# Four-layer transformer forward pass mixing attention, convolutional feed-forward, MLA and retention

A Trainium2 kernel in raw Bass, and a series of changes to it. Each change is traced through the code, then its result is given.

`plan()` builds one list, `ORDER`, and every engine walks that list in order, executing the steps that concern it. SP loads weight pieces into a ring of five `raw` slots, ACT copies them to `w_hi`, DVE subtracts to form `w_lo` (rings of six), and PE multiplies the split operands into `acc` with three matmuls per product. Attention jobs pass through `scores`, `soft`, `pt`, `pv` and a transposing `turn` in the four banks of `job`, and are interleaved with the weight chunks by the `pending` queue. Counting semaphores such as `w_used`, `sc_ready`, `max_done` and `y_done` order the engines, and `BANK_BEFORE` names the earlier step whose release each bank of `job` must wait for.

## The inputs

The reference program's inputs, by name, type and shape:

~~~text
x: float32 [1, 256, 1024]
w_in: float32 [1, 1024, 3080]
b_forget: float32 [1, 8]
rel_bias: float32 [1, 8, 257]
w_out: float32 [1, 1024, 1024]
ln1_g: float32 [1, 1024]
ln1_b: float32 [1, 1024]
w_up: float32 [1, 1024, 5632]
conv_w: float32 [1, 3, 5632]
conv_b: float32 [1, 5632]
w_down: float32 [1, 2816, 1024]
ln2_g: float32 [1, 1024]
ln2_b: float32 [1, 1024]
positions_2: int32 [1, 256]
w_in_even_2: float32 [1, 1024, 7744]
q_norm_even_2: float32 [1, 256]
w_uq_even_2: float32 [1, 256, 1536]
kv_norm_even_2: float32 [1, 256]
w_ukv_even_2: float32 [1, 256, 2048]
w_out_even_2: float32 [1, 3072, 1024]
w_in_odd_2: float32 [1, 1024, 4096]
w_out_odd_2: float32 [1, 1024, 1024]
ln_g_2: float32 [2, 1024]
ln_b_2: float32 [2, 1024]
~~~

## The kernel

This version passes the check below. Parts that the changes do not touch are left out, as marked.

~~~python
from contextlib import ExitStack
import numpy as np
import concourse.bass as bass
from concourse import mybir
ALU = mybir.AluOpType
ACT = mybir.ActivationFunctionType
AX_X = mybir.AxisListType.X
F32 = mybir.dt.float32
F32R = mybir.dt.float32r
I32 = mybir.dt.int32
P = 128
S = 256
NT = S // P
D = 1024
KT = D // P
DFF = 2816
FT = DFF // P
PIECE = 1024
RING = 6
RAW = 5
AHEAD = 4
LATE = 4
NEG = -1e30
LN_EPS = 1e-5
RMS_EPS = 1e-6
ALPHA1 = 2.0 ** 0.25
ALPHA2 = 4.0 ** 0.25
HD = 64
SCALE_64 = HD ** -0.5
SCALE_MLA = 192 ** -0.5
MAGIC = 12582912.0
TWO_PI = 6.283185307179586
PI_HALF = 1.5707963267948966
PI_SAFE = 3.1415925
# ... lines 35 to 37 left out
QA, KA, VA, FA, QB, KB, VB = 0, 512, 1024, 1536, 1544, 2056, 2568
RQ, RK, RV, RG, MQ, MKV, MKR, MG = 0, 1024, 2048, 4096, 6144, 6400, 6656, 6720
def chunks():
    out = []
    def add(name, kind, n_units, src, tiles, who, evac, pick, **kw):
        out.append(dict(name=name, kind=kind, n=n_units, src=src, tiles=tiles, who=who, evac=evac, pick=pick, **kw))
    k8 = list(range(KT))
    def cols(c0, n):
        return list(range(c0, c0 + n))
    def feat(name, c0, s, half):
        add(f"{name}{half}", "F", 2, "X", k8, "act", ("copy_feat", name[0], s, half),
            ("w_in", None, cols(c0 + 256 * half, 256)))
# ... lines 50 to 68 left out
    def mla(half):
        add(f"mg{half}", "A", 4, "X", k8, "dve", ("gate", 0), ("w_in_even", None, cols(MG + 512 * half, 512)),
            after_job=16 + 4 * half)
        heads = range(4 * half, 4 * half + 4)
        add(f"mlaq{half}", "Q1", 2, "S", [20, 21], "dve", ("mla_q", half),
            ("w_uq_even", [0, 1], [c for h in heads for c in cols(192 * h, 128)]
             + [c for h in heads for c in cols(192 * h + 128, 64)]), after_job=16 + 4 * half)
        add(f"mlakv{half}", "Q2", 2, "S", [22, 23], "act", ("mla_kv", half),
            ("w_ukv_even", [0, 1], [c for h in heads for c in cols(256 * h, 128)]
             + [c for h in heads for c in cols(256 * h + 128, 128)]), after_job=16 + 4 * half)
    def ret_qk(pair):
        for name, c0 in (("k", RK), ("q", RQ)):
            add(f"r{name}{pair}", "A", 4, "X", k8, "dve", ("rope", name, 1 - pair, 256),
                ("w_in_even", None, [c0 + 256 * h + c for h in (2 * pair, 2 * pair + 1) for c in even_perm]),
                after_job=24 * pair)
    def ret_vg(r):
        s = 1 - r % 2
        add(f"rv{r}", "A", 4, "X", k8, "act", ("copy_tok", s), ("w_in_even", None, cols(RV + 512 * r, 512)),
            after_ret=max(r - 1, 0), after_job=24 if r == 1 else 0)
        add(f"rg{r}", "A", 4, "X", k8, "dve", ("gate", s), ("w_in_even", None, cols(RG + 512 * r, 512)),
            after_ret=max(r - 1, 0), after_job=24 if r == 1 else 0)
# ... lines 90 to 110 left out
    for c, ch in enumerate(out):
# ... lines 112 to 116 left out
        at = (at + w) % 4
        ch["u0"] = u
        u += ch["n"]
        if ch["who"] == "act":
# ... lines 121 to 125 left out
CH = chunks()
BY = {ch["name"]: i for i, ch in enumerate(CH)}
PIECES = [(c, i) for c, ch in enumerate(CH) for i in range(ch["n"])]
NU = len(PIECES)
def piece_size(u):
    c, i = PIECES[u]
    return 576 if CH[c]["kind"] == "C" else 512 if (CH[c]["kind"], i) == ("Q1", 1) else PIECE
JOBS = []
for h in range(8):
    JOBS.append(dict(kind="fox", s=0, h=h, needs=["vA", "f", f"kA{h // 4}", f"qA{h // 4}"]))
for h in range(8):
    JOBS.append(dict(kind="band", s=1, h=h, needs=["vB", f"kB{h // 4}", f"qB{h // 4}"]))
for h in range(8):
    JOBS.append(dict(kind="mla", s=0, h=h % 4, needs=[f"mlaq{h // 4}", f"mlakv{h // 4}", f"mg{h // 4}"]))
for h in range(16):
    JOBS.append(dict(kind="moba", s=1 - h // 8, h=h % 8, needs=[f"m{x}{h // 8}" for x in ("k", "q", "v", "gt")]))
for j, job in enumerate(JOBS):
    job["dv"] = 128 if job["kind"] == "mla" else 64
TJ = []
def new_t(src, dst, split, bank, needs, tiles=1):
    TJ.append(dict(src=src, dst=dst, split=split, bank=bank, needs=needs, tiles=tiles))
    return len(TJ) - 1
def plan():
    order, given, pending, deferred = [], set(), [], []
    state = dict(split=0, wait=0)
    def emit(step, *gives):
        order.append(step)
        given.update(gives)
    def background():
        if pending and pending[0][0] <= given:
            _, steps, gives = pending.pop(0)
            for st in steps:
                emit(st)
            given.update(gives)
    def require(names):
        while not names <= given:
            if deferred and not pending[0][0] <= given:
                flush_turns()
            need, steps, gives = pending.pop(0)
            assert need <= given, (names - given, need - given)
            for st in steps:
                emit(st)
            given.update(gives)
    def split_to(u):
        while state["split"] < min(u, NU):
            emit(("split", state["split"]))
            state["split"] += 1
    def flush_turns():
        while deferred:
            name = deferred.pop()
            rope_turns(name)
            given.add(name)
            state["wait"] = 0
    def evacuate(c):
        name, kind = CH[c]["name"], CH[c]["evac"][0]
        if kind in ("rope", "mla_q", "rms"):
            flush_turns()
        emit(("evac", c))
        if kind in ("rope", "mla_q"):
            deferred.append(name)
            state["wait"] = 4
        else:
            given.add(name)
    def run(name, rate, needs=lambda i: set(), before_last=()):
        c = BY[name]
        ch = CH[c]
        n = ch["n"]
        late = LATE if ch["kind"] == "B" else 0
        halves = [(i, part) for i in range(n - late) for part in (0, 1)]
        halves += [(i, part) for part in (0, 1) for i in range(n - late, n)]
        for x, (i, part) in enumerate(halves):
            u = ch["u0"] + i
            require(needs(i))
            if x == len(halves) - 1:
                for st in before_last:
                    emit(st)
            emit(("mm", u, part))
            if late and part == 0 and i == n - 1:
                emit(("norm_first", ch["evac"][1]))
            if late and i >= n - late and part == 0:
                split_to(ch["u0"] + n - late + AHEAD)
            elif part == 0 or late:
                split_to(u + AHEAD + 1)
            if deferred:
                state["wait"] -= 1
                if state["wait"] == 0:
                    flush_turns()
            if x == len(halves) - 1:
                evacuate(c)
            for _ in range(rate):
                background()
    def rope_turns(name):
        kind = CH[BY[name]]["evac"]
        if kind[0] == "rope":
            tiles, dst = 4, ("attn", kind[1], kind[2])
        else:
            tiles, dst = 2, ("qpe",)
        for i in range(0, tiles, 2):
            emit(("turn", new_t(("rot", i), dst + (i,), False, 3, BY[name], 2)))
    def attention(jobs):
        n = len(jobs)
        for i in range(n + 3):
            steps, need, gives = [], set(), set()
            if i >= 3:
                j = jobs[i - 3]
                job = JOBS[j]
                per = P // job["dv"]
                if (j + 1) % per == 0:
                    tile = (j % 16 if job["kind"] in ("fox", "band") else j - 16 if job["kind"] == "mla" else j - 24) // per
                    steps.append(("turn", new_t(("y", j), ("S", tile), True, 3, j)))
                    gives.add(f"{'L1' if j < 16 else 'L2' if j < 24 else 'L3'}y{tile}")
            if i < n:
                need = set(JOBS[jobs[i]]["needs"])
                steps += [("scores", jobs[i]), ("soft", jobs[i])]
            pending.append((need, steps, gives))
            steps = []
            if 1 <= i <= n:
                steps += [("pt", jobs[i - 1])]
            if 2 <= i <= n + 1:
                steps += [("pv", jobs[i - 2])]
            if steps:
                pending.append((set(), steps, set()))
    def retention(r):
        s = set([f"rk{r // 2}", f"rq{r // 2}"])
        pending.append((s, [("ret_s", r)], set()))
        pending.append((s | {f"rv{r}", f"rg{r}"}, [("ret_o", r)], set()))
        for i in (0, 2):
            t = new_t(("ry", r, i), ("S", 8 + 4 * r + i), True, 3, r, 2)
            pending.append((set(), [("turn", t)], {f"L2y{8 + 4 * r + i}", f"L2y{9 + 4 * r + i}"}))
    def turn_x(base):
        for t in range(NT):
            if base:
                emit(("norm_rest", base - 1, t))
            for q in range(2):
                emit(("turn", new_t(("x", t, q), ("X", t, q), True, 2 * t + q, base)))
    emit(("load", "start"))
    turn_x(0)
    split_to(AHEAD)
    for name in ("kA0", "qA0", "f"):
        run(name, 0)
    run("vA", 0)
    attention(range(0, 8))
    for name in ("kA1", "qA1", "kB0", "qB0"):
        run(name, 1)
    run("vB", 1)
    attention(range(8, 16))
    for name in ("kB1", "qB1"):
        run(name, 1)
    run("out1", 1, lambda i: {f"L1y{i}"}, [("load", "ln", 0)])
    turn_x(1)
    for j in range(FT + 2):
        if j < FT:
            run(f"up{j}", 0)
        if 1 <= j <= FT:
            emit(("gelu", j - 1))
        if j >= 2:
            emit(("h_split", j - 2))
    emit(("tables",))
    run("down", 0, before_last=[("load", "ln", 1)])
    turn_x(2)
    emit(("load", "even"))
    run("mqkv", 0)
    run("mg0", 0)
    emit(("turn", new_t(("kpe", 0), ("kpe", 0), False, 3, 0)))
    for i in (0, 2):
        emit(("turn", new_t(("mn", i), ("S", 20 + i), True, 3, 0, 2)))
    for name in ("mlaq0", "mlakv0"):
        run(name, 0)
    attention(range(16, 20))
    for name in ("rk0", "rq0"):
        run(name, 1)
    require({"L2y3"})
    run("mg1", 0)
    for name in ("mlaq1", "mlakv1"):
        run(name, 0)
    attention(range(20, 24))
    retention(0)
    run("rv0", 1)
    run("rg0", 1)
    retention(1)
    require({"L2y7"})
    for name in ("rv1", "rg1"):
        run(name, 1)
    for name in ("rk1", "rq1"):
        run(name, 1)
    retention(2)
    require({"L2y15"})
    for name in ("rv2", "rg2"):
        run(name, 1)
    retention(3)
    run("rv3", 1)
    require({"L2y19"})
    run("rg3", 1)
    run("out2", 1, lambda i: {f"L2y{i}"}, [("load", "ln", 2)])
    turn_x(3)
    for name in ("mk0", "mq0", "mv0", "mgt0"):
        run(name, 0)
    attention(range(24, 32))
    for name in ("mk1", "mq1", "mv1", "mgt1"):
        run(name, 1)
    attention(range(32, 40))
    run("out3", 1, lambda i: {f"L3y{i}"}, [("load", "ln", 3)])
    emit(("norm_rest", 3, 0))
    emit(("norm_rest", 3, 1))
    emit(("store",))
    assert not pending, pending
    return order
ORDER = plan()
assert [s[1] for s in ORDER if s[0] == "evac"] == list(range(len(CH)))
RANK = {n: i for i, n in enumerate(s[1] for s in ORDER if s[0] == "turn")}
SPLITS = [s[1] for s in ORDER if s[0] == "turn" and TJ[s[1]]["split"]]
SPLIT_RANK = {n: i for i, n in enumerate(SPLITS)}
BANKS = dict(scores=lambda n: [n % 2], pt=lambda n: [2], pv=lambda n: [3], turn=lambda n: [TJ[n]["bank"]],
             ret_s=lambda n: [0], ret_o=lambda n: [1, 2])
BANK_BEFORE = {}
_last = {}
for _s in ORDER:
    if _s[0] in BANKS:
        _banks = BANKS[_s[0]](_s[-1])
        BANK_BEFORE[_s] = sorted({_last[b] for b in _banks if b in _last})
        _last.update({b: _s for b in _banks})
FILLED = {}
_seen = {}
for _s in ORDER:
    if _s[0] == "turn":
        d = TJ[_s[1]]["dst"]
        if d[0] == "S":
            for _i in range(TJ[_s[1]]["tiles"]):
                _seen[("S", d[1] + _i)] = _s[1]
        elif d[0] == "X":
            _seen[d] = _s[1]
        else:
            _seen[d[:3] if d[0] == "attn" else d[:1]] = _s[1]
    elif _s[0] in ("mm", "scores", "ret_s"):
        FILLED[_s] = dict(_seen)
Y_TURN = {TJ[n]["src"][1]: n for n in RANK if TJ[n]["src"][0] == "y"}
_tiles = sorted(Y_TURN)
Y_SLOT = {j: i % 2 for i, j in enumerate(_tiles)}
Y_BEFORE = {}
for _i, _j in enumerate(_tiles):
    for _k in range(_j - P // JOBS[_j]["dv"] + 1, _j + 1):
        Y_SLOT[_k] = _i % 2
        if _i >= 2:
            Y_BEFORE[_k] = Y_TURN[_tiles[_i - 2]]
ROT_READ, _r = {}, None
for _s in ORDER:
    if _s[0] == "turn" and TJ[_s[1]]["src"][0] in ("rot", "mn", "kpe"):
        _r = _s[1]
    elif _s[0] == "evac":
        ROT_READ[_s[1]] = _r
RET_TURN = {r: max((n for n in RANK if TJ[n]["src"][:2] == ("ry", r)), key=RANK.get) for r in range(4)}
CONST = {}
_at = 0
for _name, _n in (("ident", P), ("causal", 3 * P), ("band", P), ("cumA", 4), ("cumB", 4),
                  ("inv64", 32), ("inv256", 128)):
    CONST[_name] = (_at, _at + _n)
    _at += _n
NCONST = _at
def constants():
    c = np.zeros((P, NCONST), np.float32)
    def put(name, a):
        c[:, CONST[name][0]:CONST[name][1]] = a
# ... lines 388 to 400 left out
def decay_table():
    g = 1.0 - 2.0 ** (-5.0 - np.arange(4, dtype=np.float64))
    d = np.arange(S)[None, :] - np.arange(P)[:, None]
    t = np.where(d[None] >= 0, g[:, None, None] ** np.maximum(d, 0)[None], 0.0) / 16.0
    return np.ascontiguousarray(t.transpose(1, 0, 2)).astype(np.float32)
def build(nc, t):
    with ExitStack() as ctx:
        def sb(name, shape, dt=F32):
            return ctx.enter_context(nc.sbuf_tensor(name, shape, dt))
        def sem(name):
            return ctx.enter_context(nc.semaphore(name))
# ... lines 412 to 415 left out
        X_lo = sb("X_lo", [P, KT, S], F32R)
        S_hi = sb("S_hi", [P, 24, S], F32R)
        S_lo = sb("S_lo", [P, 24, S], F32R)
        res = sb("res", [P, NT, D])
        decay = sb("decay", [P, 4, S])
        ryb = sb("ryb", [P, NT, 512])
        cst = sb("cst", [P, NCONST])
        qT = [sb(f"qT{s}", [P, 4, S]) for s in (0, 1)]
        kT = [sb(f"kT{s}", [P, 4, S]) for s in (0, 1)]
        vv = [sb(f"v{s}", [P, NT, 512]) for s in (0, 1)]
        gate = sb("gate", [P, 2, NT, 512])
        qpeT = sb("qpeT", [P, 2, S])
        kpeT = sb("kpeT", [P, 1, S])
        rot = sb("rot", [P, NT, 512])
        rtmp = sb("rtmp", [P, NT, 512])
        pr = sb("pr", [P, 2, 3 * P])
        ptb = sb("ptb", [P, 2, 3 * P])
        yb = sb("yb", [P, 2, NT, P])
        small = sb("small", [P, 96])
        tab64 = sb("tab64", [P, 2, NT, 32])
        tab256 = sb("tab256", [P, 2, NT, 128])
        cvp = sb("cvp", [P, 4, 2, FT])
        posi = sb("posi", [P, NT], I32)
        cumA = rot[:, 0, :].rearrange("p (g s) -> p g s", g=2)
        cumB = rot[:, 1, :].rearrange("p (g s) -> p g s", g=2)
        acc = ctx.enter_context(nc.psum_tensor("acc", [P, 4, 512], F32))
        job = ctx.enter_context(nc.psum_tensor("job", [P, 4, 512], F32))
        fox = rtmp[:, :, :].rearrange("p t (a s) -> p (t a) s", a=2)
        bias = gate[:, :, :, :].rearrange("p s t n -> p (s t n)").rearrange("p (h k) -> p h k", h=8)
        conv = [vv[b][:, 0, :].rearrange("p (i s) -> p i s", i=2) for b in (0, 1)]
        gel = [vv[b][:, 1, 0:256] for b in (0, 1)]
        hh = [vv[b][:, 1, 256:512] for b in (0, 1)]
        gb = gate[:, :, :, :].rearrange("p s t n -> p s (t n)")
        rgain = pr[:, :, :].rearrange("p b n -> p (b n)")[:, 0:512]
        ang = qT[0][:, 0:2, 0:160]
        turns = qT[0][:, 2:4, 0:160]
        wrap = qT[1][:, 0:2, 0:160]
        sin_arg = kT[0][:, 0:2, 0:160]
        cos_arg = kT[0][:, 2:4, 0:160]
        posf = small[:, 90:92]
        bforget = small[:, 80:81]
        neg_max = small[:, 0:4].rearrange("p (b t) -> p b t", b=2)
        rsum = small[:, 64:70].rearrange("p (b t) -> p b t", b=3)
        rinv = small[:, 8:10]
        rdbl = small[:, 10:12]
        stats = small[:, 12:36].rearrange("p (t q s) -> p t q s", t=2, q=2)
        mv = small[:, 36:40].rearrange("p (t a) -> p t a", t=2)
        rstd_in = small[:, 40:44]
        rstd = small[:, 44:48]
        half_neg = small[:, 48:52]
        ssq = small[:, 56:60]
        def const(name):
            a, b = CONST[name]
            return cst[:, a:b]
        ident = const("ident")
        landed = [sem(f"landed{i}") for i in range(RAW)]
        hi_done, lo_done, w_used = sem("hi_done"), sem("lo_done"), sem("w_used")
        evac_act, evac_dve = sem("evac_act"), sem("evac_dve")
        t_ready, t_hi, t_lo = sem("t_ready"), sem("t_hi"), sem("t_lo")
        sc_ready, max_done, exp_done = sem("sc_ready"), sem("max_done"), sem("exp_done")
        pt_ready, pt_copied, o_ready, y_done = sem("pt_ready"), sem("pt_copied"), sem("o_ready"), sem("y_done")
        const_in, ident_in, bias_in = sem("const_in"), sem("ident_in"), sem("bias_in")
        x_in = [sem(f"x_in{i}") for i in range(2 * NT)]
        pos_in, bf_in, conv_in = sem("pos_in"), sem("bf_in"), sem("conv_in")
        ln_g_in, ln_b_in, even_in, rg_in = sem("ln_g_in"), sem("ln_b_in"), sem("even_in"), sem("rg_in")
        first_done = sem("first_done")
        ang_done, sin_done, tab_done = sem("ang_done"), sem("sin_done"), sem("tab_done")
        z_ready, ln_ready = sem("z_ready"), sem("ln_ready")
        tap_act, tap_dve, gelu_done, h_done, h_hi, h_lo = (sem("tap_act"), sem("tap_dve"), sem("gelu_done"),
                                                           sem("h_done"), sem("h_hi"), sem("h_lo"))
        pow_done, x_ready = sem("pow_done"), sem("x_ready")
        pow_in = sem("pow_in")
        mn_ready = sem("mn_ready")
        sq_done = sem("sq_done")
        half_ready = sem("half_ready")
        th_done = sem("th_done")
        rot_prod, rot_ready = sem("rot_prod"), sem("rot_ready")
        rs_ready, rp_done, ro_ready, ry_done = sem("rs_ready"), sem("rp_done"), sem("ro_ready"), sem("ry_done")
        stored = sem("stored")
        qn_copied, kpe_prod = sem("qn_copied"), sem("kpe_prod")
        dve_chain, act_chain, pool_chain = sem("dve_chain"), sem("act_chain"), sem("pool_chain")
        block = ctx.enter_context(nc.Block())
        ROT = [c for c, ch in enumerate(CH) if ch["evac"][0] in ("rope", "rms", "mla_q")]
        ROPES = [c for c in ROT if CH[c]["evac"][0] != "rms"]
        GATE = [c for c, ch in enumerate(CH) if ch["evac"][0] == "gate"]
        POW = []
        for s_ in ORDER:
            if s_[0] == "norm_first":
                POW.append(("norm", s_[1], 0))
            elif s_[0] == "evac" and CH[s_[1]]["evac"][0] == "norm":
                POW.append(("norm", CH[s_[1]]["evac"][1], 1))
            elif s_[0] == "evac" and CH[s_[1]]["evac"][0] == "rms":
                POW.append(("rms",))
            elif s_[0] == "ret_o":
                POW.append(("ret", s_[1]))
        def chunk_waits(eng, c):
            for b in CH[c]["before"]:
                eng.wait_ge(evac_act if CH[b]["who"] == "act" else evac_dve, CH[b]["count"])
        def wait_chunk_evac(eng, name):
            ch = CH[BY[name]]
            eng.wait_ge(evac_act if ch["who"] == "act" else evac_dve, ch["count"])
        def after_waits(eng, ch):
            if ch.get("after_job"):
                eng.wait_ge(y_done, ch["after_job"])
            if ch.get("after_ret"):
                eng.wait_ge(ry_done, ch["after_ret"])
        def place(n):
            return job[:, TJ[n]["bank"], :]
        def bank_free(eng, step):
            for before in BANK_BEFORE[step]:
                kind, n = before[0], before[-1]
                if kind == "scores":
                    eng.wait_ge(max_done, n + 1)
                elif kind == "pt":
                    eng.wait_ge(pt_copied, n + 1)
                elif kind == "pv":
                    eng.wait_ge(y_done, n + 1)
                elif kind == "ret_s":
                    eng.wait_ge(rp_done, n + 1)
                elif kind == "ret_o":
                    eng.wait_ge(ry_done, n + 1)
                elif TJ[n]["split"]:
                    eng.wait_ge(t_lo, SPLIT_RANK[n] + 1)
                else:
                    eng.wait_ge(t_hi, RANK[n] + 1)
        @block.sync
        def _(sp):
            def load_piece(u):
                n = piece_size(u)
                if u >= RAW:
                    sp.wait_ge(lo_done, u - RAW + 1)
                sp.dma_start(raw[:, u % RAW, 0:n], t["w"][u, :, 0:n]).then_inc(landed[u % RAW], 16)
            for step in ORDER:
                if step == ("load", "start"):
                    sp.dma_start(ident, t["const"][:, 0:P]).then_inc(ident_in, 16)
                    for i in range(2 * NT):
                        tt, q = divmod(i, 2)
                        sp.dma_start(res[:, tt, q * 512:(q + 1) * 512],
                                     t["x"][0, tt * P:(tt + 1) * P, q * 512:(q + 1) * 512]).then_inc(x_in[i], 16)
                    for u in range(RAW):
                        load_piece(u)
                        if u == 2:
                            sp.dma_start(cst[:, P:], t["const"][:, P:]).then_inc(const_in, 16)
                            sp.dma_start(bforget, t["b_forget"]).then_inc(bf_in, 16)
                    sp.dma_start(bias[:, :, :], t["bias"]).then_inc(bias_in, 16)
                    sp.dma_start(posi[:], t["positions_2"]).then_inc(pos_in, 16)
                    sp.dma_start(cvp[:], t["conv"]).then_inc(conv_in, 16)
                    sp.dma_start(decay[:], t["decay"]).then_inc(even_in, 16)
                elif step[0] == "split":
                    if step[1] + RAW < NU:
                        load_piece(step[1] + RAW)
                elif step == ("store",):
                    for i in range(2 * NT):
                        tt, q = divmod(i, 2)
                        sp.wait_ge(x_ready, 2 * NT * 3 + i + 1)
                        sp.dma_start(t["out"][0, tt * P:(tt + 1) * P, q * 512:(q + 1) * 512],
                                     res[:, tt, q * 512:(q + 1) * 512]).then_inc(stored, 16)
            sp.wait_ge(stored, 16 * 2 * NT)
        @block.tensor
        def _(pe):
            def three(out, a_hi, a_lo, b_hi, b_lo, start, stop):
                nc.tensor.matmul(out, a_hi, b_hi, start=start, stop=False)
                nc.tensor.matmul(out, a_hi, b_lo, start=False, stop=False)
                return nc.tensor.matmul(out, a_lo, b_hi, start=False, stop=stop)
            def wait_operand(step, ch, keys):
                seen = FILLED[step]
                if ch["name"] == "down":
                    pe.wait_ge(h_lo, max(k[1] for k in keys) + 1)
                else:
                    pe.wait_ge(t_lo, max(SPLIT_RANK[seen[k]] for k in keys) + 1)
            def mm(step):
                u, part = step[1], step[2]
                c, i = PIECES[u]
                ch = CH[c]
                hi, lo = (X_hi, X_lo) if ch["src"] == "X" else (S_hi, S_lo)
                wh, wl = w_hi[:, u % RING, :], w_lo[:, u % RING, :]
                kind, b0, tiles = ch["kind"], ch["bank"], ch["tiles"]
                if i == 0 and part == 0:
                    chunk_waits(pe, c)
                if part == 0:
                    pe.wait_ge(lo_done, u + 1)
                last = None
                if kind == "F":
                    wait_operand(step, ch, [("X", tt, part) for tt in range(NT)])
                    for k in range(4 * part, 4 * part + 4):
                        w = slice(k * P, (k + 1) * P)
                        last = three(acc[:, b0, i * S:(i + 1) * S], wh[:, w], wl[:, w], hi[:, k, :], lo[:, k, :],
                                     k == 0, k == KT - 1)
                elif kind == "A":
                    x = 2 * i + part
                    k = tiles[x]
                    wait_operand(step, ch, [("X", tt, k // 4) for tt in range(NT)])
                    w = slice(part * 512, (part + 1) * 512)
                    for tt in range(NT):
                        last = three(acc[:, b0 + tt, :], hi[:, k, tt * P:(tt + 1) * P], lo[:, k, tt * P:(tt + 1) * P],
                                     wh[:, w], wl[:, w], x == 0, x == len(tiles) - 1)
                elif kind in ("B", "C"):
                    k, tt = tiles[i], part
                    wait_operand(step, ch, [("X", tt, k // 4)] if ch["src"] == "X" else [("S", k)])
                    n = 512 if kind == "B" else 288
                    for nn in range(2):
                        w = slice(nn * n, (nn + 1) * n)
                        last = three(acc[:, b0 + tt * 2 + nn, 0:n], hi[:, k, tt * P:(tt + 1) * P],
                                     lo[:, k, tt * P:(tt + 1) * P], wh[:, w], wl[:, w], i == 0, i == len(tiles) - 1)
                    if kind == "B" and part == 0 and i == ch["n"] - 1:
                        last.then_inc(first_done, 1)
                elif i == 0:
                    wait_operand(step, ch, [("S", k) for k in tiles])
                    for f in (2 * part, 2 * part + 1):
                        for x, k in enumerate(tiles):
                            w = slice(x * 512 + f * P, x * 512 + f * P + P)
                            last = three(acc[:, b0 + f // 2, (f % 2) * S:(f % 2 + 1) * S], wh[:, w], wl[:, w],
                                         hi[:, k, :], lo[:, k, :], x == 0, x == 1)
                else:
                    n = 256 if kind == "Q1" else 512
                    for x, k in enumerate(tiles):
                        w = slice(x * n, x * n + n)
                        last = three(acc[:, b0 + 2 + part, 0:n], hi[:, k, part * P:(part + 1) * P],
                                     lo[:, k, part * P:(part + 1) * P], wh[:, w], wl[:, w], x == 0, x == 1)
                if part == 1:
                    last.then_inc(w_used, 1)
            def scores(step):
                j = step[1]
                jb = JOBS[j]
                s, h = jb["s"], jb["h"]
                for name in jb["needs"]:
                    if CH[BY[name]]["evac"][0] not in ("gate", "rope", "forget"):
                        wait_chunk_evac(pe, name)
                bank_free(pe, step)
                out = job[:, j % 2, :]
                blocks = [(out[:, 0:P], 0, P), (out[:, P:3 * P], 1, S)]
                seen = FILLED[step]
                if jb["kind"] in ("mla", "moba"):
                    keys = [("qpe",), ("kpe",)] if jb["kind"] == "mla" else [("attn", "q", s), ("attn", "k", s)]
                    pe.wait_ge(t_hi, max(RANK[seen[k]] for k in keys) + 1)
                for dst, tt, nk in blocks:
                    q = slice(tt * P, (tt + 1) * P)
# ... lines 653 to 668 left out
            def pt(step):
                j = step[1]
                pe.wait_ge(exp_done, j + 1)
                bank_free(pe, step)
                for b in range(3):
                    last = nc.tensor.transpose(job[:, 2, b * P:(b + 1) * P], pr[:, j % 2, b * P:(b + 1) * P], ident)
                last.then_inc(pt_ready, 1)
            def pv(step):
                j = step[1]
                jb = JOBS[j]
                s, h, dv = jb["s"], jb["h"], jb["dv"]
                pe.wait_ge(pt_copied, j + 1)
                bank_free(pe, step)
                b = ptb[:, j % 2, :]
                v = slice(h * dv, (h + 1) * dv)
                nc.tensor.matmul(job[:, 3, 0:dv], b[:, 0:P], vv[s][:, 0, v], start=True, stop=True)
                nc.tensor.matmul(job[:, 3, P:P + dv], b[:, P:2 * P], vv[s][:, 0, v], start=True, stop=False)
                nc.tensor.matmul(job[:, 3, P:P + dv], b[:, 2 * P:3 * P], vv[s][:, 1, v], start=False, stop=True)\
                    .then_inc(o_ready, 1)
            def turn(step):
# ... lines 689 to 693 left out
                if kind == "x":
                    _, tt, q = tj["src"]
                    if tj["needs"] == 0:
                        pe.wait_ge(x_in[2 * tt + q], 16)
                        pe.wait_ge(ident_in, 16)
                    else:
                        pe.wait_ge(x_ready, 2 * NT * (tj["needs"] - 1) + 2 * tt + q + 1)
                    for i in range(4):
                        k = 4 * q + i
                        last = nc.tensor.transpose(out[:, i * P:(i + 1) * P], res[:, tt, k * P:(k + 1) * P], ident)
                else:
                    for tt in range(NT):
                        if kind == "rot":
                            pe.wait_ge(rot_ready, NT * ROT.index(tj["needs"]) + tt + 1)
                            src = rot[:, tt, tj["src"][1] * P:]
                        elif kind == "kpe":
# ... lines 710 to 737 left out
            def ret_o(step):
                r = step[1]
                s = 1 - r % 2
                wait_chunk_evac(pe, f"rv{r}")
                pe.wait_ge(rp_done, r + 1)
                bank_free(pe, step)
                b = ptb[:, r % 2, :]
                nc.tensor.matmul(job[:, 1, :], b[:, 0:P], vv[s][:, 0, :], start=True, stop=True)
                nc.tensor.matmul(job[:, 2, :], b[:, P:2 * P], vv[s][:, 0, :], start=True, stop=False)
                nc.tensor.matmul(job[:, 2, :], b[:, 2 * P:3 * P], vv[s][:, 1, :], start=False, stop=True)\
                    .then_inc(ro_ready, 1)
            for step in ORDER:
                if step[0] == "mm":
                    mm(step)
                elif step[0] == "scores":
                    scores(step)
                elif step[0] == "pt":
                    pt(step)
# ... lines 756 to 763 left out
        def wait_acc(eng, c):
            eng.wait_ge(w_used, CH[c]["u0"] + CH[c]["n"])
        def t_dest(n):
            tj = TJ[n]
# ... lines 768 to 783 left out
        def _(act):
            def split(u):
                n = piece_size(u)
                act.wait_ge(landed[u % RAW], 16 * (u // RAW + 1))
                if u >= RING:
                    act.wait_ge(w_used, u - RING + 1)
                nc.scalar.activation(w_hi[:, u % RING, 0:n], raw[:, u % RAW, 0:n], ACT.Copy).then_inc(hi_done, 1)
            def turn(n):
                hi, _, src = t_dest(n)
                act.wait_ge(t_ready, RANK[n] + 1)
                nc.scalar.activation(hi, src, ACT.Copy).then_inc(t_hi, 1)
            def evac(c):
# ... lines 796 to 832 left out
                elif kind == "conv":
# ... lines 834 to 842 left out
                    last.then_inc(tap_act, 1)
            def soft(j):
                act.wait_ge(max_done, j + 1)
                if j >= 3:
                    act.wait_ge(y_done, j - 2)
                b = j % 2
                nc.scalar.activation(pr[:, b, 0:P], pr[:, b, 0:P], ACT.Exp, bias=neg_max[:, b, 0:1],
                                     accum_out=rsum[:, j % 3, 0:1])
                nc.scalar.activation(pr[:, b, P:3 * P], pr[:, b, P:3 * P], ACT.Exp, bias=neg_max[:, b, 1:2],
                                     accum_out=rsum[:, j % 3, 1:2]).then_inc(exp_done, 1)
            def pt(j):
                act.wait_ge(pt_ready, j + 1)
                if j >= 2:
                    act.wait_ge(o_ready, j - 1)
                if j in (24, 25):
                    act.wait_ge(ro_ready, 4)
                nc.scalar.activation(ptb[:, j % 2, :], job[:, 2, 0:3 * P], ACT.Copy).then_inc(pt_copied, 1)
            def gelu(j):
                act.wait_ge(evac_dve, CH[BY[f"up{j}"]]["count"])
                nc.scalar.activation(gel[j % 2], conv[j % 2][:, 1, :], ACT.Gelu_apprx_tanh).then_inc(gelu_done, 1)
            def h_split(j):
                act.wait_ge(h_done, j + 1)
                nc.scalar.activation(S_hi[:, j, :], hh[j % 2], ACT.Copy).then_inc(h_hi, 1)
            for step in ORDER:
# ... lines 867 to 870 left out
                elif step[0] == "evac":
                    evac(step[1])
                elif step[0] == "soft":
                    soft(step[1])
                elif step[0] == "pt":
                    pt(step[1])
# ... lines 877 to 887 left out
        def _(dve):
            chained = [0]
            def link(ins):
                chained[0] += 1
                ins.then_inc(dve_chain, 1)
                dve.wait_ge(dve_chain, chained[0])
            def split(u):
                n = piece_size(u)
                dve.wait_ge(hi_done, u + 1)
                if u >= RING:
                    dve.wait_ge(w_used, u - RING + 1)
                nc.vector.tensor_tensor(w_lo[:, u % RING, 0:n], raw[:, u % RAW, 0:n],
                                        w_hi[:, u % RING, 0:n].bitcast(F32), ALU.subtract).then_inc(lo_done, 1)
            def turn(n):
                if TJ[n]["split"]:
                    hi, lo, src = t_dest(n)
                    dve.wait_ge(t_hi, RANK[n] + 1)
                    nc.vector.tensor_tensor(lo, src, hi.bitcast(F32), ALU.subtract).then_inc(t_lo, 1)
            def rope(c):
# ... lines 907 to 911 left out
                if r == 0:
                    dve.wait_ge(tab_done, 1)
                if ROT_READ[c] is not None and kind != "rms":
                    dve.wait_ge(t_ready, RANK[ROT_READ[c]] + 1)
                if r >= 1:
# ... lines 917 to 934 left out
            def evac(c):
# ... lines 936 to 981 left out
                elif kind == "conv":
# ... lines 983 to 991 left out
                    last.then_inc(evac_dve, 1)
            def soft(j):
                jb = JOBS[j]
                b = j % 2
                dve.wait_ge(sc_ready, j + 1)
# ... lines 997 to 1015 left out
            def pv(j):
                jb = JOBS[j]
                b, dv, h = j % 3, jb["dv"], jb["h"]
                per = P // dv
# ... lines 1020 to 1031 left out
                if gated:
                    wait_chunk_evac(dve, [n for n in jb["needs"] if n.startswith("mg")][0])
                for tt in range(NT):
                    o = yb[:, slot, tt, (j % per) * dv:(j % per + 1) * dv]
# ... lines 1036 to 1042 left out
            def h_split(j):
                dve.wait_ge(h_hi, j + 1)
                nc.vector.tensor_tensor(S_lo[:, j, :], hh[j % 2], S_hi[:, j, :].bitcast(F32), ALU.subtract).then_inc(h_lo, 1)
# ... lines 1046 to 1061 left out
            def norm(c, tt):
                ch = CH[c]
                l, b = ch["evac"][1], ch["bank"] + 2 * tt
                if tt == 0:
                    dve.wait_ge(first_done, l + 1)
                last = nc.vector.scalar_tensor_tensor(
                    res[:, tt, :].rearrange("p (b n) -> p b n", b=2), res[:, tt, :].rearrange("p (b n) -> p b n", b=2),
# ... lines 1069 to 1079 left out
            def norm_rest(l, tt):
                dve.wait_ge(ln_g_in, 16 * (l + 1))
                link(nc.vector.scalar_tensor_tensor(res[:, tt, :], res[:, tt, :], mv[:, tt, 0:1], gb[:, 0, :],
                                                    ALU.subtract, ALU.mult))
                dve.wait_ge(ln_b_in, 16 * (l + 1))
                dve.wait_ge(pow_done, POW.index(("norm", l, tt)) + 1)
                for q in range(2):
                    v = slice(q * 512, (q + 1) * 512)
                    nc.vector.scalar_tensor_tensor(res[:, tt, v], res[:, tt, v], rstd[:, tt:tt + 1], gb[:, 1, v],
                                                   ALU.mult, ALU.add).then_inc(x_ready, 1)
            def ret_s(r):
                dve.wait_ge(rs_ready, r + 1)
                dve.wait_ge(o_ready, 24)
                if r >= 2:
                    dve.wait_ge(ro_ready, r - 1)
                if r == 0:
                    dve.wait_ge(even_in, 16)
                nc.vector.tensor_tensor(ptb[:, r % 2, 0:S], job[:, 0, 0:S], decay[:, r, :], ALU.mult)
                nc.vector.tensor_tensor(ptb[:, r % 2, S:S + P], job[:, 0, S:S + P], decay[:, r, 0:P], ALU.mult)\
                    .then_inc(rp_done, 1)
# ... lines 1100 to 1117 left out
            for step in ORDER:
# ... lines 1119 to 1122 left out
                elif step[0] == "evac":
                    evac(step[1])
                elif step[0] == "soft":
                    soft(step[1])
                elif step[0] == "pv":
                    pv(step[1])
# ... lines 1129 to 1141 left out
        def _(pool):
# ... lines 1143 to 1145 left out
            def power(key, a, b):
                i = POW.index(key)
                pool.wait_ge(pow_in, i + 1)
                nc.gpsimd.tensor_tensor(rstd[:, a:b], rstd_in[:, a:b], half_neg[:, 0:b - a], ALU.pow).then_inc(pow_done, 1)
# ... lines 1150 to 1171 left out
            for step in ORDER:
# ... lines 1173 to 1185 left out
                elif step[0] == "gelu":
# ... lines 1187 to 1190 left out
                    nc.gpsimd.tensor_tensor(hh[j % 2], conv[j % 2][:, 0, :], gel[j % 2], ALU.mult).then_inc(h_done, 1)
                elif step[0] == "load" and step[1] == "ln":
                    l = step[2]
                    pool.wait_ge(*((y_done, 16), (x_ready, 2 * NT), (ry_done, 4), (y_done, 40))[l])
# ... lines 1195 to 1245 left out
def kernel(**inputs):
# ... lines 1247 to 1250 left out
    for name, a in lay_out(inputs).items():
        a = np.ascontiguousarray(a)
        arrays[f"in_{name}"] = a
        t[name] = nc.dram_tensor(f"in_{name}", a.shape, mybir.dt.from_np(a.dtype), kind="ExternalInput").ap()
    t["out"] = nc.dram_tensor("out_0", (1, S, D), F32, kind="ExternalOutput").ap()
# ... lines 1256 to 1259 left out
~~~

## The check

Each version is built for the chip and then run in the instruction-level simulator with its race detector on. The run must end, and the outputs must be finite and agree with the reference within bounds. A version can fail by a data race (a PSUM bank conflict among them), a semaphore race, a deadlock, NaN or inf, wrong values, a read of memory that it has not written, or a refusal by the build. The simulator fills memory that was never written with NaN and refuses most reads of bytes that still belong to an earlier tile.

## Change 1, to the kernel above

~~~diff
--- before.py
+++ after.py
@@ -226,6 +226,9 @@
         n = len(jobs)
         for i in range(n + 3):
             steps, need, gives = [], set(), set()
+            if i < n:
+                need = set(JOBS[jobs[i]]["needs"])
+                steps.append(("scores", jobs[i]))
             if i >= 3:
                 j = jobs[i - 3]
                 job = JOBS[j]
@@ -235,8 +238,7 @@
                     steps.append(("turn", new_t(("y", j), ("S", tile), True, 3, j)))
                     gives.add(f"{'L1' if j < 16 else 'L2' if j < 24 else 'L3'}y{tile}")
             if i < n:
-                need = set(JOBS[jobs[i]]["needs"])
-                steps += [("scores", jobs[i]), ("soft", jobs[i])]
+                steps.append(("soft", jobs[i]))
             pending.append((need, steps, gives))
             steps = []
             if 1 <= i <= n:
@@ -249,6 +251,7 @@
         s = set([f"rk{r // 2}", f"rq{r // 2}"])
         pending.append((s, [("ret_s", r)], set()))
         pending.append((s | {f"rv{r}", f"rg{r}"}, [("ret_o", r)], set()))
+        pending.extend((set(), [], set()) for _ in range(3))
         for i in (0, 2):
             t = new_t(("ry", r, i), ("S", 8 + 4 * r + i), True, 3, r, 2)
             pending.append((set(), [("turn", t)], {f"L2y{8 + 4 * r + i}", f"L2y{9 + 4 * r + i}"}))
@@ -309,12 +312,12 @@
     for name in ("rk1", "rq1"):
         run(name, 1)
     retention(2)
-    require({"L2y15"})
+    require({"L2y11"})
     for name in ("rv2", "rg2"):
         run(name, 1)
     retention(3)
+    require({"L2y15"})
     run("rv3", 1)
-    require({"L2y19"})
     run("rg3", 1)
     run("out2", 1, lambda i: {f"L2y{i}"}, [("load", "ln", 2)])
     turn_x(3)
@@ -478,7 +481,7 @@
         x_in = [sem(f"x_in{i}") for i in range(2 * NT)]
         pos_in, bf_in, conv_in = sem("pos_in"), sem("bf_in"), sem("conv_in")
         ln_g_in, ln_b_in, even_in, rg_in = sem("ln_g_in"), sem("ln_b_in"), sem("even_in"), sem("rg_in")
-        first_done = sem("first_done")
+        first_done, half_done = sem("first_done"), sem("half_done")
         ang_done, sin_done, tab_done = sem("ang_done"), sem("sin_done"), sem("tab_done")
         z_ready, ln_ready = sem("z_ready"), sem("ln_ready")
         tap_act, tap_dve, gelu_done, h_done, h_hi, h_lo = (sem("tap_act"), sem("tap_dve"), sem("gelu_done"),
@@ -584,7 +587,7 @@
                 else:
                     pe.wait_ge(t_lo, max(SPLIT_RANK[seen[k]] for k in keys) + 1)
             def mm(step):
-                u, part = step[1], step[2]
+                u, part, whole = step[1], step[2], len(step) == 3
                 c, i = PIECES[u]
                 ch = CH[c]
                 hi, lo = (X_hi, X_lo) if ch["src"] == "X" else (S_hi, S_lo)
~~~

The change emits `scores` ahead of the delayed `y` turn, puts three empty entries before each retention's turns, requires earlier retention tiles around `rv2` and `rv3`, and adds two unused names. Two things are to be checked: whether `ORDER` places `ret_o` of retention r-2 before the evacuations overwriting its `vv` and `gate` halves, and whether every wait in `scores` can be met before that turn runs.

`rv2` and `rg2` use `s = 1 - r % 2` = 1, the half that `rv0` and `rg0` filled, and carry `after_ret` 1; `rv3` and `rg3` use half 0 and carry 2. `after_waits` turns these into `ry_done` counts, one per retention. `pending` is popped only from the front, and each `retention` queues `ret_o` ahead of its turns. Tile 11 is 8 + 4·0 + 3, so `require({"L2y11"})` puts retention 0's `ret_o` before `rv2`. Tile 15 is 8 + 4·1 + 3, so `require({"L2y15"})` puts retention 1's before `rv3` and `rg3`. The empty entries need nothing and emit nothing.

`scores` waits for evacuations named in `needs`, for bank j % 2, and, for `mla` and `moba`, for turns in `FILLED`. Entries pop only when `need` is in `given`; `BANK_BEFORE` and `FILLED` name earlier steps, and between consecutive jobs the bank's release is `max_done` from job j - 2. The `y` turn uses bank 3 and fills an `S` tile, so none of these waits refers to it.

`half_done` is never waited on, and `whole` is never read.

Verdict: it passes the check.

Result: the version passed the check.

## Change 2, to the kernel above

~~~diff
--- before.py
+++ after.py
@@ -226,6 +226,9 @@
         n = len(jobs)
         for i in range(n + 3):
             steps, need, gives = [], set(), set()
+            if i < n:
+                need = set(JOBS[jobs[i]]["needs"])
+                steps.append(("scores", jobs[i]))
             if i >= 3:
                 j = jobs[i - 3]
                 job = JOBS[j]
~~~

In `attention`, the change adds a block that sets `need` and appends `("scores", jobs[i])` before the `y` turn, keeping the later lines that do the same. Two things are to be checked: whether `BANK_BEFORE` gives each `scores` step only releases that can arrive before it runs, and whether `sc_ready` advances exactly once per job, as `soft` counts it.

`BANK_BEFORE` is a dictionary keyed by the step tuple, and the loop over `ORDER` assigns `BANK_BEFORE[_s]` and then sets `_last` for the step's banks. `ORDER` now holds `("scores", 0)` twice, with nothing else on bank 0 between the two. At the second occurrence `_last[0]` is `("scores", 0)` itself, so the entry is overwritten with the step's own name.

PE looks the entry up at both occurrences. At the first one, `bank_free` takes the `scores` branch, `eng.wait_ge(max_done, n + 1)`, with n = 0: PE needs `max_done` at 1 before issuing any score matmul of job 0. That count is the release given by `soft(0)` on DVE, which stands at `dve.wait_ge(sc_ready, j + 1)` and needs `sc_ready` at 1. Only PE's scores of job 0 could supply that, so PE waits for DVE and DVE for PE.

The second place is broken too: 40 jobs now have 80 `scores` steps, while `soft` counts one per job. PE stops inside the first of them, so the circle is met first.

Verdict: it deadlocks.

Result: the version deadlocked.

~~~text
DeadlockException: Deadlock detected!
simulate(): machine quiescent with 30 timeline(s) still parked — deadlock:
  Core 0: DVE waits for PE, PE waits for DVE.
  Core 0: DVE is stuck at I-7763 (EventSemaphore, just before kernel.py:1015): sc_ready (S
~~~

## Change 3, on top of change 1

This one passes the check and is taken as given; later changes start from it.

~~~diff
--- before.py
+++ after.py
@@ -481,7 +481,7 @@
         x_in = [sem(f"x_in{i}") for i in range(2 * NT)]
         pos_in, bf_in, conv_in = sem("pos_in"), sem("bf_in"), sem("conv_in")
         ln_g_in, ln_b_in, even_in, rg_in = sem("ln_g_in"), sem("ln_b_in"), sem("even_in"), sem("rg_in")
-        first_done, half_done = sem("first_done"), sem("half_done")
+        first_done = sem("first_done")
         ang_done, sin_done, tab_done = sem("ang_done"), sem("sin_done"), sem("tab_done")
         z_ready, ln_ready = sem("z_ready"), sem("ln_ready")
         tap_act, tap_dve, gelu_done, h_done, h_hi, h_lo = (sem("tap_act"), sem("tap_dve"), sem("gelu_done"),
@@ -587,7 +587,7 @@
                 else:
                     pe.wait_ge(t_lo, max(SPLIT_RANK[seen[k]] for k in keys) + 1)
             def mm(step):
-                u, part, whole = step[1], step[2], len(step) == 3
+                u, part = step[1], step[2]
                 c, i = PIECES[u]
                 ch = CH[c]
                 hi, lo = (X_hi, X_lo) if ch["src"] == "X" else (S_hi, S_lo)
~~~

## Change 4, on top of change 3

~~~diff
--- before.py
+++ after.py
@@ -202,10 +202,8 @@
             emit(("mm", u, part))
             if late and part == 0 and i == n - 1:
                 emit(("norm_first", ch["evac"][1]))
-            if late and i >= n - late and part == 0:
-                split_to(ch["u0"] + n - late + AHEAD)
-            elif part == 0 or late:
-                split_to(u + AHEAD + 1)
+            if part == 0 or late:
+                split_to(u + AHEAD + (1 if part == 0 else 0))
             if deferred:
                 state["wait"] -= 1
                 if state["wait"] == 0:
~~~

The change replaces the separate split limit for the last `LATE` pieces of a kind `B` chunk with one rule, `u + AHEAD`, plus one on part 0. Two things are to be checked: whether no `split` waiting for `w_used` precedes, in an engine's order, a turn that a remaining part-0 `mm` needs, and whether `w_hi` and `w_lo` slots are refilled only after their part-1 reads.

`out1` is a kind `B` chunk of 8 pieces starting at `u0`. Its halves run pieces 0 to 3 complete, then part 0 of pieces 4 to 7, then part 1 of those four. After part 0 of piece 6 the new rule calls `split_to(u0 + 11)`, emitting split u0 + 10. With `RING` 6, ACT waits there for `w_used` at u0 + 5, which includes part 1 of piece 4; only u0 + 4 pieces have finished.

`out1` starts with the last 12 entries of jobs 8 to 15 still queued, and rate 1 pops at most one after each half. The ninth to eleventh pops follow part 0 of pieces 4 to 6, so `pv` of job 15 comes just after that split, and `require` for `L1y7` then emits its `y` turn. DVE waits for `hi_done` in the split and never reaches `pv(15)`. PE's turn on bank 3 needs `y_done` at 16, so part 0 of piece 7 and part 1 of piece 4 never issue, and ACT stays blocked.

The second place holds: both splits wait for `w_used`, raised only when `part == 1`. That protection closes the circle.

Verdict: it deadlocks.

Result: the version deadlocked.

~~~text
DeadlockException: Deadlock detected!
simulate(): machine quiescent with 8 timeline(s) still parked — deadlock:
  Core 0: DVE waits for ACT, ACT waits for PE, PE waits for DVE.
  Core 0: DVE is stuck at I-7789 (EventSemaphore, just before kernel.py:900): hi_done (Sem105) is 35 and must be >= 36. ACT I-6305 (Activation, kernel.py:791) would add 1, but ACT is stuck at it; 199 more instructions would add to it.
  Core 0: ACT is stuck at I-6305 (Activation, kernel.py:791): w_used (Sem107) is 29 and must be >= 30. PE I-1580 (Matmult, kernel.py:580) would add 1, but comes 15 instructions after I-1562, where PE is stuck; 205 more instructions would add to it.
[cut]
~~~
